# A change to a kernel

A Trainium2 kernel in Tile. Each change is traced through the code before it is run; then its result is given, and at the end why.

## The inputs

From the reference program:

~~~python
D_MODEL = 1024
BATCH = 1
SEQ = 512
DEPTH = 1
N_META = 16
GRID_W = 64
Q_BLOCK = 128
ROPE_THETA = 10000.0
MLA_HEADS = 4
Q_LORA = 256
KV_LORA = 128
NOPE_DIM = 128
ROPE_DIM = 64
V_DIM = 128
QK_DIM = NOPE_DIM + ROPE_DIM
GQA_HEADS = 4
GQA_KV_HEADS = 2
GQA_DIM = 128
AXIAL_HALF = GQA_DIM // 2
MLA_WIDTH = MLA_HEADS * V_DIM
GQA_WIDTH = GQA_HEADS * GQA_DIM
MIX_WIDTH = MLA_WIDTH + GQA_WIDTH
IN_SPLITS = (Q_LORA, KV_LORA, ROPE_DIM, GQA_HEADS * GQA_DIM, GQA_KV_HEADS * GQA_DIM, GQA_KV_HEADS * GQA_DIM)
IN_COLS = sum(IN_SPLITS)
IN_OFFSETS = tuple(int(o) for o in np.cumsum(IN_SPLITS)[:-1])
N_EXPERTS = 32
TOP_K = 4
D_FF = D_MODEL
SWIGLU_LIMIT = 7.0
SWIGLU_ALPHA = 1.702
RMS_EPS = 1e-6
LN_EPS = 1e-5
DEEPNORM_ALPHA = (2.0 * DEPTH) ** 0.25
DEEPNORM_BETA = (8.0 * DEPTH) ** -0.25
CHUNK = 64
N_PREV_CHUNKS = 8
BAND = (N_PREV_CHUNKS + 1) * CHUNK
HEAD_DIM = 64
H_A = 8
H_B = 4
V_DIM_B = 2 * HEAD_DIM
W_A = H_A * HEAD_DIM
QK_B = H_B * 2 * HEAD_DIM
REL_CLIP = 128
def setup_inputs(seed=0):
    out = dict(first_inputs(seed))
    for name, value in second_inputs(seed + 1).items():
        if name != "x":
            out[name + "_2"] = value
    return out
def setup_inputs(seed=0):
    import zlib
    import numpy as np
    out = dict(_drawn_inputs(seed))
    spreads = {}
    factors = {'b_router': 3.862,
     'b_gate_up': 8.0,
     'b_down': 5.836,
     'b_gate_2': 6.491,
     'rel_bias_2': 3.876,
     'lambda_q1_2': 8.0,
     'lambda_k1_2': 8.0,
     'lambda_q2_2': 64.0,
     'lambda_k2_2': 51.616,
     'subln_g_2': 5.459,
     'ln1_b_2': 2.712,
     'ln2_b_2': 2.797}
    for name, (base, spread) in spreads.items():
        noise = np.random.default_rng([zlib.crc32(name.encode()), seed]).standard_normal(out[name].shape)
        drawn = base * np.exp(spread * noise) if base else spread * noise
        out[name] = __import__('jax').numpy.asarray(drawn.astype(out[name].dtype))
    for name, factor in factors.items():
        out[name] = (out[name] * factor).astype(out[name].dtype)
    return out
~~~

## The kernel

This version passes the check below. Parts that the changes do not touch are left out, as marked.

~~~python
from contextlib import ExitStack
import numpy as np
import concourse.bass as bass
import concourse.tile as tile
from concourse import mybir
from concourse._compat import with_exitstack
F32 = mybir.dt.float32
F32R = mybir.dt.float32r
BF16 = mybir.dt.bfloat16
I32 = mybir.dt.int32
U32 = mybir.dt.uint32
AF = mybir.ActivationFunctionType
# ... lines 13 to 16 left out
P = 128
D = 1024
S = 512
NT = S // P
NM = 16
L = S + NM
KD = D // P
# ... lines 24 to 27 left out
PAIR = 20
ALPHA = 2.0 ** 0.25
# ... lines 30 to 39 left out
def _constants():
# ... lines 41 to 68 left out
    for k, v in parts.items():
        off[k] = (o, v.shape[1])
        o += v.shape[1]
# ... lines 72 to 74 left out
class Stream:
    def __init__(self, tc):
        self.nc = tc.nc
        self.src, self.shape = [], []
        self.raw_pools, self.hl_pools = {}, {}
        self.raw, self.hl = {}, {}
        self.on_pool = set()
        self.halves = set()
# ... lines 83 to 85 left out
    def open_raw(self, key, pool, n):
        self.raw_pools[key], self.raw_of[key] = (pool, n), []
    def open_hl(self, key, pool, n):
        self.hl_pools[key], self.hl_of[key] = (pool, n), []
    def add(self, src, a, b):
        self.src.append(src)
        self.shape.append((a, b))
    def _oldest(self, pools, of, done, j):
        best = None
        for key, (_, n) in pools.items():
            if key and j >= self.tail:
                continue
            last = of[key][-n] if len(of[key]) >= n else -1
            if last < done and (best is None or last < best[0]):
                best = (last, key)
# ... lines 101 to 109 left out
    def dma(self, n=1 << 30):
        while self.n_dma < n:
# ... lines 112 to 115 left out
            a, b = self.shape[j]
# ... lines 117 to 122 left out
            if isinstance(s, list):
                w = b // len(s)
                for i, x in enumerate(s):
                    self.nc.sync.dma_start(out=d[:, :, i * w:(i + 1) * w], in_=x)
            elif j in self.halves:
# ... lines 128 to 134 left out
    def split(self, n=1 << 30, ahead=True):
        while self.n_split < n and self._hl_key() is not None:
            for _ in self.split_steps(1):
# ... lines 138 to 140 left out
    def split_steps(self, m, lows=None):
# ... lines 142 to 145 left out
        pool, bufs = self.hl_pools[key]
        a, b = self.shape[j]
        t = self.raw.pop(j)
        hi = pool.tile([P, CH], F32R, tag="whi", bufs=bufs, name="whi")
        lo = pool.tile([P, CH], F32R, tag="wlo", bufs=bufs, name="wlo")
        w = a * b // m
        for i in range(m):
            sl = slice(i * w, (i + 1) * w)
            nc.scalar.activation(out=hi[:, sl], in_=t[:, sl], func=AF.Copy)
            eng = lows[i] if lows else nc.gpsimd if j in self.on_pool else nc.vector
# ... lines 156 to 160 left out
            yield
    def get(self, keep=0, n=1 << 30):
# ... lines 163 to 166 left out
        a, b = self.shape[j]
# ... lines 168 to 174 left out
def bcast_rows(ap, n, offset=0):
    return bass.AP(tensor=ap.tensor, offset=ap.offset + offset, ap=[[0, P], [1, n]])
@with_exitstack
def tile_kernel(ctx: ExitStack, tc: tile.TileContext, a, out, cst):
# ... lines 179 to 182 left out
        return stack.enter_context(tc.tile_pool(name=name, bufs=kw.pop("bufs", 1), **kw))
    keep = open_pool(ctx, "keep")
    main = open_pool(ctx, "main")
    small = open_pool(ctx, "small", bufs=6)
    ps_ = ExitStack()
    ps = [None]
    dram = ctx.enter_context(tc.tile_pool(name="dram", bufs=1, space=DRAM))
    def bank(name="b"):
        return ps[0].tile([P, 512], F32, tag="b", bufs=3, name=name)
    def xbank(name="x"):
        return ps[0].tile([P, 512], F32, tag="x", bufs=1, name=name)
    def dbank(name="s"):
        return ps[0].tile([P, 2, 512], F32, tag="s", bufs=2, name=name)
# ... lines 196 to 200 left out
    st = Stream(tc)
    st.open_raw(0, main, NBUF_RAW)
    st.open_hl(0, main, NBUF_HL)
# ... lines 204 to 219 left out
    def add_expert(stream, e):
        for c in range(2):
            for k in range(0, KD, 2):
# ... lines 223 to 226 left out
        for k in range(0, KD, 2):
# ... lines 228 to 231 left out
    st.halves.update((0, 1))
    st.on_pool.update(j for j in range(2, len(st.src)) if j != 3)
# ... lines 234 to 238 left out
    st.on_pool.update(len(st.src) + j for j in (3, 6, 9, 12))
    for v in range(NE):
# ... lines 241 to 243 left out
        st.on_pool.update(range(len(st.src) - 12, len(st.src)) if v == PAIR else [len(st.src) - 2])
    n_moe = len(st.src)
    st.tail = n_moe
# ... lines 247 to 249 left out
    for j in range(4):
        st.add([w2[:, c + j * P:c + (j + 1) * P].rearrange("(k p) c -> p k c", p=P) for c in (0, 512)], KD, 2 * P)
# ... lines 252 to 254 left out
    st.on_pool.update(range(n2 + 1, len(st.src)))
    for grp in range(2):
        for br_ in range(2):
            for cc in range(2):
                c0 = 3072 + br_ * D + grp * 512 + cc * 256
                add_rows(w2, 0, D, c0, c0 + 256)
        for nm in ("w_branch_a_2", "w_branch_b_2"):
            add_rows(a[nm][0], 0, 512, grp * 512, grp * 512 + 512)
    for c in range(2):
        add_rows(a["w_out_2"][0], 0, D, c * 512, c * 512 + 512, 4)
    for qd in range(4):
        for cc in range(4):
            c0 = qd * 1024 + cc * 256
            add_rows(a["w_ff1_2"][0], 0, D, c0, c0 + 256)
        for c in range(2):
            add_rows(a["w_ff2_2"][0], qd * D, qd * D + D, c * 512, c * 512 + 512, 4)
    cs = keep.tile([P, _LONG], F32, name="cs")
    def const(name):
        o, n = _OFF[name]
        return cs[:, o:o + n]
# ... lines 275 to 288 left out
    def pow_mhalf(dst, n, w):
        nc.gpsimd.tensor_tensor(out=dst, in0=dst, in1=mhalf[:n, :w], op=ALU.pow)
    def mm3(o, lh, ll, rh, rl, start, stop):
        nc.tensor.matmul(o, ll, rh, start=start, stop=False)
        nc.tensor.matmul(o, lh, rl, start=False, stop=False)
        nc.tensor.matmul(o, lh, rh, start=False, stop=stop)
# ... lines 295 to 300 left out
    def transposes(dst, src_cols, n):
        for j, s in enumerate(src_cols):
            nc.tensor.transpose(dst[:, j, :n], s, ident[:n, :n])
    def four(b):
        return b.rearrange("p (k n) -> p k n", k=4)
    def flat(b):
        return b.rearrange("p k n -> p (k n)")
    def rows_ln(*args, **kw):
        for _ in ln_steps(*args, **kw):
            pass
    def ln_steps(x, g, b, dst, n=P, eps=1e-5, stats=None, add=None, cut=1):
        stt = small.tile([P, 2, 6], F32, tag="bnst", name="bnst") if stats is None else stats
        mv = small.tile([P, 2], F32, tag="bnmv", name="bnmv")
        rs = small.tile([P, 1], F32, tag="bnrs", name="bnrs")
        for j in range(2 if stats is None else 0):
            nc.vector.bn_stats(out=stt[:n, j], in_=x[:, j * 512:(j + 1) * 512])
        nc.vector.bn_aggr(out=mv[:n], in_=stt[:n])
        nc.vector.tensor_scalar(out=rs[:n], in0=mv[:n, 1:2], scalar1=eps, scalar2=None, op0=ALU.add)
        pow_mhalf(rs[:n], n, 1)
        for c in range(cut):
            sl = (slice(None), slice(c * D // cut, (c + 1) * D // cut))
            nc.vector.scalar_tensor_tensor(out=x[sl], in0=x[sl], scalar=mv[:n, 0:1], in1=g[:n][sl], op0=ALU.subtract, op1=ALU.mult)
            if add:
                nc.scalar.mul(x[sl], x[sl], rs[:n])
                yield
                add.tensor_tensor(out=dst[sl], in0=x[sl], in1=b[:n][sl], op=ALU.add)
            else:
                nc.vector.scalar_tensor_tensor(out=dst[sl], in0=x[sl], scalar=rs[:n], in1=b[:n][sl], op0=ALU.mult, op1=ALU.add)
    b1 = ctx.enter_context(ExitStack())
    mla0 = open_pool(b1, "mla0")
    qa = mla0.tile([P, 2, 2, S], F32R, tag="u1", name="qa")
    mT_h = mla0.tile([P, 2, L], F32R, name="mT_h")
    mT_l = mla0.tile([P, 2, L], F32R, name="mT_l")
    c1 = mla0.tile([P, 5, 64], F32, name="c1")
    s1 = mla0.tile([P, 5, 64], F32, name="s1")
    go = mla0.tile([P, 8], F32, name="go")
    gq = ExitStack()
    gqp = open_pool(gq, "gqp")
# ... lines 339 to 346 left out
    hT_h = pa.tile([P, KD, L], F32R, name="hT_h")
    hT_l = pa.tile([P, KD, L], F32R, name="hT_l")
    zr_ = ExitStack()
    zr = open_pool(zr_, "zr", side="right")
    z0 = [zr.tile([P, 512], F32, tag="z0", bufs=3, name="z0") for _ in range(3)]
# ... lines 352 to 356 left out
    g_bc = pln.tile([P, D], F32, name="g_bc")
    b_bc = pln.tile([P, D], F32, name="b_bc")
    xs = [pln.tile([P, D], F32, tag="xin", bufs=4, name="xin") for _ in range(NT)]
    xs.append(z34.rearrange("p a b -> p (a b)"))
    nc.sync.dma_start(out=xs[0], in_=a["x"][0, 0:P])
    nc.sync.dma_start(out=g_bc, in_=bcast_rows(a["ln_emb_g"], D))
    nc.sync.dma_start(out=b_bc, in_=bcast_rows(a["ln_emb_b"], D))
# ... lines 364 to 381 left out
    def h_norm(i):
        n = P if i < NT else NM
        x = xs[i][:n]
        rows_ln(x, g_bc, b_bc, x, n)
# ... lines 386 to 389 left out
    def h_turn(i):
        n = P if i < NT else NM
        x = xs[i][:n]
        for j in range(2):
            b = four(tbank())
            transposes(b, [x[:, (4 * j + k) * P:(4 * j + k + 1) * P] for k in range(4)], n)
            sl = (slice(None), slice(4 * j, 4 * j + 4), slice(i * P, i * P + n))
# ... lines 397 to 399 left out
    def project(i, acc, c0, w, chunk, ks, passes=(0, 1, 2)):
        n = P if i < NT else NM
        for kk in ks:
            sl = (slice(None), kk, slice(i * P, i * P + n))
            for p in passes:
                nc.tensor.matmul(acc[:n, c0:w], (hT_l, hT_h, hT_h)[p][sl], chunk[(0, 0, 1)[p]][:, kk % 4, c0:w],
                                 start=kk == 0 and p == 0, stop=kk == KD - 1 and p == 2)
# ... lines 407 to 411 left out
        acc = psz.tile([P, 512], F32, tag="zm" if i % 2 else "z", bufs=1, name="z")
# ... lines 413 to 428 left out
    def project_kv(i, ks):
        if i not in accs:
            accs[i] = psz.tile([P, 512], F32, tag="zk" if i < NT else "zm", bufs=4 if i < NT else 1, name="zk")
        project(i, accs[i], 0, 512, ckv, ks)
# ... lines 433 to 436 left out
    for _ in steps:
        pass
    h_norm(1)
    for _ in st.split_steps(2, (nc.gpsimd, nc.gpsimd)):
# ... lines 441 to 472 left out
    def rope_rows(src, cos, sin, H, W, out_, pool, n=P, between=lambda: None):
# ... lines 474 to 485 left out
    def latent_rows():
        ss = [small.tile([P, 2], F32, tag="ss2", name="ss2") for _ in range(5)]
# ... lines 488 to 497 left out
        yield
# ... lines 499 to 507 left out
    def latent_turn(i):
        n, z = (P if i < NT else NM), z0[i]
        k0 = 0 if i < NT else 2
        b = four(tbank())
        for k in range(k0, 4):
            nc.tensor.transpose(b[:, k, :n], z[:n, k * P:(k + 1) * P], ident[:n, :n])
        sl = (slice(None), slice(0, 2), slice(i * P, i * P + n))
# ... lines 515 to 518 left out
    def qk_rows(i, acc, H, tab, key):
# ... lines 520 to 522 left out
        ss = small.tile([P, 4], F32, tag="ss", name="ss")
# ... lines 524 to 529 left out
        def finish():
# ... lines 531 to 533 left out
            yield
        return finish()
    def q_turn(i):
        b = four(bank("tr") if ps[0] else tbank())
        r = rot["q", i]
        transposes(b, [r[:, h * P:(h + 1) * P] for h in range(4)], P)
        sl = slice(i * P, (i + 1) * P)
        evac_split(b, qT_h[:, :, sl], qT_l[:, :, sl])
    def k_turn(h):
        b = four(tbank())
# ... lines 544 to 557 left out
    for _ in steps:
# ... lines 559 to 593 left out
    ps[0] = open_pool(ps_, "ps", space=PSUM)
    def attention(pool, order, s_terms, v_of, finish, first=None):
# ... lines 596 to 598 left out
        def scores(j):
            s = dbank("sc")
            terms = s_terms(*units[j])
            for c in range(2):
                o = s[:, c, :L // 2]
                sl = slice(c * (L // 2), (c + 1) * (L // 2))
                for m, (lh, ll, rh, rl) in enumerate(terms):
                    mm3(o, lh, ll, rh[:, sl], rl[:, sl], m == 0, m == len(terms) - 1)
            return s[:, :, :L // 2]
        def exps(j, sv):
            mx = small.tile([P, 1], F32, tag="mx", name="mx")
            nc.vector.tensor_reduce(out=mx, in_=sv, axis=AX.XY, op=ALU.max, negate=True)
            pr = pool.tile([P, L], F32, tag="pr", bufs=4, name="pr")
            den = small.tile([P, 1], F32, tag="den", name="den")
# ... lines 613 to 618 left out
        def turn(j):
# ... lines 620 to 624 left out
            b = four(bank("pt"))
            pr, _ = probs.pop(j)
# ... lines 627 to 641 left out
        def accum(j):
# ... lines 643 to 650 left out
            for k in range(NT + 1):
# ... lines 652 to 654 left out
                mm3(o, vh, vl, ph, pl, k == 0, k == NT)
# ... lines 656 to 658 left out
        for j in range(N + 3):
            if first and j in first:
                first[j]()
# ... lines 662 to 674 left out
        for g in late:
            for _ in g:
                pass
    def finisher(pool, oT_h, oT_l, sqs, g0):
        started = set()
        def finish(pairs, o):
            (h0, p0), (h1, _) = pairs
            parts = []
            for (h, p), w in (((h0, 0), S),) if h0 == h1 else (((h0, p0), S // 2), ((h1, p0), S // 2)):
                sl = slice(p * w, (p + 1) * w)
                so = slice(0, w) if h == h0 else slice(w, S)
# ... lines 686 to 690 left out
            yield 1
            for src, hi, lo, g in parts:
                nc.vector.scalar_tensor_tensor(out=lo, in0=src, scalar=g, in1=hi.bitcast(F32), op0=ALU.mult, op1=ALU.subtract)
            if h0 == h1:
                dst, terms = sqs, [sq]
            else:
                dst, terms = sqs[:, p0 * S // 2:(p0 + 1) * S // 2], [sq[:, :S // 2], sq[:, S // 2:]]
            new = not started & {p for _, p in pairs}
            started.update(p for _, p in pairs)
            terms = terms if new else [dst] + terms
            if len(terms) == 1:
                nc.scalar.copy(dst, terms[0])
            else:
                nc.vector.tensor_tensor(out=dst, in0=terms[0], in1=terms[1], op=ALU.add)
            for x in terms[2:]:
                nc.vector.tensor_tensor(out=dst, in0=dst, in1=x, op=ALU.add)
        return finish
    def token_rms(sqs):
# ... lines 709 to 711 left out
        r = small.tile([P, NT], F32, tag="trms", name="trms")
# ... lines 713 to 720 left out
    res = [pb.tile([P, D], F32, tag="resg", bufs=4, name="resg") for _ in range(NT)]
    for t in range(NT):
        nc.sync.dma_start(out=res[t], in_=h_d[t * P:(t + 1) * P])
    def g_terms(h, t):
        sl = slice(t * P, (t + 1) * P)
        return [(qT_h[:, h, sl], qT_l[:, h, sl], kT_h[:, h // 2], kT_l[:, h // 2])]
    def g_v(h, kt, n):
        sl = (slice(0, n), kt, slice((h // 2) * P, (h // 2 + 1) * P))
        return v_h[sl], v_l[sl]
    gp = {}
    def g_proj(c, t, ks):
        if (c, 0) not in gp:
            s0, s1_ = dbank(), dbank()
            for u, o in enumerate((s0[:, 0], s1_[:, 0], s0[:, 1], s1_[:, 1])):
                gp[c, u] = o
            gp["w"] = st.get(n=9)
        wh, wl = gp["w"]
        for k in ks:
            sl = (slice(None), k, slice(t * P, (t + 1) * P))
            mm3(gp[c, t], oT_h[sl], oT_l[sl], wh[:, k], wl[:, k], k == 0, k == 3)
# ... lines 741 to 745 left out
    for c in range(2):
        for t in range(NT):
            g_proj(c, t, range(4) if c or t > 1 else (3,))
            if c == 0 and t == 0:
                rg = token_rms(sqs)
                for u in range(NT):
                    nc.scalar.mul(res[u], res[u], ALPHA)
# ... lines 753 to 778 left out
    wh, wl = st.get()
    wh4 = wh.rearrange("p k (h c) -> p k h c", h=4)
    wl4 = wl.rearrange("p k (h c) -> p k h c", h=4)
    qrot = []
    for t in range(NT):
        b = bank("qr")[:, :256].rearrange("p (h c) -> p h c", h=4)
        for k in range(2):
            sl = (slice(None), k, slice(t * P, (t + 1) * P))
            mm3(b, qa[:, 0][sl], qa[:, 1][sl], wh4[:, k, :, P:], wl4[:, k, :, P:], k == 0, k == 1)
# ... lines 788 to 792 left out
        for k in range(2):
            mm3(b, wh4[:, k, h, :P], wl4[:, k, h, :P], qa[:, 0, k], qa[:, 1, k], k == 0, k == 1)
        evac_scaled(b, mq_h[:, h], mq_l[:, h], SM)
    wh, wl = st.get()
    wh4 = wh[:, 0].rearrange("p (h c) -> p h c", h=4)
    wl4 = wl[:, 0].rearrange("p (h c) -> p h c", h=4)
    for j in range(2):
        b = dbank("kn")
        for u in range(2):
            h = 2 * j + u
            mm3(b[:, u], wh4[:, h, :P], wl4[:, h, :P], mT_h[:, 0, :S], mT_l[:, 0, :S], True, True)
        evac_split(b, mk_h[:, 2 * j:2 * j + 2, :S], mk_l[:, 2 * j:2 * j + 2, :S])
    bm = xbank("knm")
    for h in range(4):
        mm3(bm[:, h * NM:(h + 1) * NM], wh4[:, h, :P], wl4[:, h, :P], mT_h[:, 0, S:], mT_l[:, 0, S:], True, True)
    evac_split(bm[:, :4 * NM].rearrange("p (h n) -> p h n", h=4), mk_h[:, :, S:], mk_l[:, :, S:])
    for j in range(2):
        b = four(bank("tr"))
# ... lines 811 to 814 left out
    for i in (0, 2, 4):
        b = dbank("vm") if i < NT else bank("vm").unsqueeze(1)
        for u in range(2 if i < NT else 1):
            n = P if i < NT else NM
            sl = (slice(None), 0, slice((i + u) * P, (i + u) * P + n))
            mm3(b[:n, u].rearrange("p (h c) -> p h c", h=4), mT_h[sl], mT_l[sl], wh4[:, :, P:], wl4[:, :, P:], True, True)
        e = min(i + 2, 5)
        evac_split(b[:n, :e - i], mv_h[:n, i:e], mv_l[:n, i:e])
    def m_terms(h, t):
        sl = slice(t * P, (t + 1) * P)
        pr = slice(64 * (h % 2), 64 * (h % 2) + 64)
        return [(mr_h[pr, h // 2, sl], mr_l[pr, h // 2, sl], mT_h[pr, 1], mT_l[pr, 1]),
                (mq_h[:, h, sl], mq_l[:, h, sl], mk_h[:, h], mk_l[:, h])]
    def m_v(h, kt, n):
        sl = (slice(0, n), kt, slice(h * P, (h + 1) * P))
        return mv_h[sl], mv_l[sl]
    oT_h = mla0.tile([P, 4, S], F32R, tag="u1", name="oTm_h")
    chunks = []
    first_acc = []
    def m_proj(acc, t, cs_, ks):
        sl = slice(t * P, (t + 1) * P)
        for c in cs_:
            for k in ks:
                mm3(acc[:, c], oT_h[:, k, sl], oT_l[:, k, sl], chunks[c][0][:, k], chunks[c][1][:, k], k == 0, k == 3)
    def early_proj(c):
        if c == 0:
            first_acc.append(dbank("op"))
        chunks.append(st.get(keep=c))
# ... lines 843 to 852 left out
    xr = open_pool(xr_, "xr", side="right")
# ... lines 854 to 857 left out
    res = [pd.tile([P, D], F32, tag="resm", bufs=4, name="resm") for _ in range(NT)]
    g_bc = pd.tile([P, D], F32, name="g1_bc")
    b_bc = pd.tile([P, D], F32, name="b1_bc")
    wr = pd.tile([P, KD, NE], F32, name="wr")
# ... lines 862 to 864 left out
    for t in range(NT):
        nc.sync.dma_start(out=res[t], in_=h_d[t * P:(t + 1) * P])
        if t == 0:
            nc.sync.dma_start(out=g_bc, in_=bcast_rows(a["ln1_g"], D))
            nc.sync.dma_start(out=b_bc, in_=bcast_rows(a["ln1_b"], D))
# ... lines 870 to 876 left out
    bw = xr.tile([P, CH], F32, tag="raw", bufs=2, name="bw")
    bw_b, bw_h, bw_l = bw[:, :768], bw[:, 768:1536].bitcast(F32R), bw[:, :768].bitcast(F32R)
    for q in range(4):
        pr = slice(q * NE, (q + 1) * NE)
        nc.sync.dma_start(out=bw[pr, :512], in_=a["b_gate_up"][0][:, q * 512:(q + 1) * 512])
        nc.sync.dma_start(out=bw[pr, 512:768], in_=a["b_down"][0][:, q * 256:(q + 1) * 256])
    def expert_biases():
# ... lines 884 to 888 left out
        for i, part in enumerate((bw_h, bw_l)):
            for q in range(4):
                pr = slice(q * NE, (q + 1) * NE)
                r0 = q // 2 * 64 + i * NE
                dst = bstk[r0:r0 + NE].bitcast(F32)
                nc.sync.dma_start(out=dst[:, q % 2 * 512:(q % 2 + 1) * 512], in_=part[pr, :512].bitcast(F32))
                nc.sync.dma_start(out=dst[:, 1024 + q % 2 * 256:1280 + q % 2 * 256], in_=part[pr, 512:768].bitcast(F32))
    st.open_raw(1, xr, 2)
    st.dma(st.n_dma + 1)
    def proj_tile(t):
        if t == 0:
            acc = first_acc[0]
        else:
            acc = dbank("op")
            m_proj(acc, t, range(2), range(3))
            yield acc
        m_proj(acc, t, range(2), (3,))
        yield acc
    def proj_all(t):
        return list(proj_tile(t))[-1]
    def norm_tile(t, acc):
        r = res[t]
        stats = small.tile([P, 2, 6], F32, tag="bnst", name="bnst")
        for c in range(2):
            h = r[:, c * 512:(c + 1) * 512]
            nc.vector.scalar_tensor_tensor(out=h, in0=acc[:, c], scalar=rm[:, t:t + 1], in1=h, op0=ALU.mult, op1=ALU.add)
            nc.vector.bn_stats(out=stats[:, c], in_=h)
        rows_ln(r, g_bc, b_bc, r, stats=stats, add=nc.gpsimd if t < NT - 1 else None, cut=1 if t < NT - 1 else 2)
# ... lines 917 to 930 left out
    def turn_h1(t):
        r = res[t]
        h1T[t] = pd.tile([P, KD, P], F32, tag="h1T", bufs=2, name="h1T")
        d = dbank("trh") if t == NT - 1 else None
        for j in range(2):
            b = four(bank("trh") if d is None else d[:, j])
# ... lines 937 to 939 left out
    def logits(t):
# ... lines 941 to 943 left out
        for k in range(KD):
            nc.tensor.matmul(b, h1T[t][:, k], wr[:, k], start=k == 0, stop=k == KD - 1)
        return b
    def choose(t, b):
        nc.vector.tensor_tensor(out=lg[:, t], in0=b, in1=br_bc, op=ALU.add)
        nc.vector.max(out=top[:, t], in_=lg[:, t])
        nmx = small.tile([P, 1], F32, tag="mx", name="nmx")
        den = small.tile([P, 1], F32, tag="den", name="den")
# ... lines 952 to 964 left out
        for j, s in enumerate((pid[:, 4 * t:4 * t + 4], ghi[:, t].bitcast(F32), glo[:, t])):
# ... lines 966 to 971 left out
    def places(t, b):
        sl = slice(4 * t, 4 * t + 4)
# ... lines 974 to 981 left out
    def table_out(b, n, c0):
        sl = slice(c0, c0 + n)
# ... lines 984 to 986 left out
    acc = proj_all(0)
    rm = token_rms(sqs)
    norm_tile(0, acc)
    acc = proj_all(1)
# ... lines 991 to 993 left out
    acc = proj_all(2)
# ... lines 995 to 1001 left out
    acc = next(steps)
# ... lines 1003 to 1022 left out
    st.open_raw(3, pe, 4)
    st.dma()
    def further_slots():
# ... lines 1026 to 1034 left out
        def turned(dst, src, n):
            nc.vector.tensor_copy(out=dst[:, :NE - n], in_=src[:, n:])
            nc.vector.tensor_copy(out=dst[:, NE - n:], in_=src[:, :n])
# ... lines 1038 to 1045 left out
        yield
# ... lines 1047 to 1058 left out
        yield
# ... lines 1060 to 1065 left out
        yield
# ... lines 1067 to 1070 left out
        for tb in (order, sxf, gate[:, :NE]):
# ... lines 1072 to 1080 left out
            yield
# ... lines 1082 to 1085 left out
        yield
# ... lines 1087 to 1098 left out
        slot = rt.tile([P, 16], F32, name="slot")
        nc.vector.scalar_tensor_tensor(out=slot, in0=jq, scalar=-128.0, in1=pos, op0=ALU.mult, op1=ALU.add)
        yield
# ... lines 1102 to 1104 left out
        for j, s in enumerate((pid, ghi.bitcast(F32).rearrange("p t k -> p (t k)"), glo.rearrange("p t k -> p (t k)"))):
            nc.gpsimd.tensor_tensor(out=rv[:, :, j, :NOV], in0=voh, in1=s.unsqueeze(2).to_broadcast([P, 16, NOV]), op=ALU.mult)
        yield
        for t in range(NT):
            sl = slice(4 * t, 4 * t + 4)
            nc.vector.tensor_tensor(out=soh[:, sl], in0=iota.unsqueeze(1).to_broadcast([P, 4, P]), in1=slot[:, sl].unsqueeze(2).to_broadcast([P, 4, P]), op=ALU.is_equal)
            if t % 2:
                yield
# ... lines 1113 to 1120 left out
        yield
# ... lines 1122 to 1125 left out
    def block2_constants():
# ... lines 1127 to 1130 left out
        for j, nm in enumerate(("lambda_q1_2", "lambda_k1_2", "lambda_q2_2", "lambda_k2_2")):
# ... lines 1132 to 1136 left out
        for _ in range(12):
            yield
# ... lines 1139 to 1151 left out
        yield
# ... lines 1153 to 1156 left out
        yield
# ... lines 1158 to 1170 left out
    def x_to_T():
        xh = pe.tile([P, KD, P], F32R, tag="xh", bufs=2, name="xh")
        xl = pe.tile([P, KD, P], F32R, tag="xl", bufs=2, name="xl")
        for j in range(2):
            b = four(bank("trx"))
# ... lines 1176 to 1178 left out
    def bias(acc, half, c, s):
        for n in range(2):
            pr = slice(half[n] * 64, half[n] * 64 + 64)
            nc.tensor.matmul(acc[:, n], s[pr].to_broadcast([64, P]), bstk[pr, c[n]:c[n] + 512], start=True, stop=False)
    def rows2(accs, xs, get, ks, last):
        wh, wl = get()
        for u, sx in enumerate(xs):
            acc = accs(u)
            for k in range(2):
                for n in range(2):
                    sl = slice(n * 512, (n + 1) * 512)
                    mm3(acc[:, n], sx[0][:, ks + k], sx[1][:, ks + k], wh[:, k, sl], wl[:, k, sl], False, last and k == 1)
# ... lines 1191 to 1203 left out
    def act_to_T(ac, at, c):
        b = four(bank("tra"))
        transposes(b, [ac[:, k * P:(k + 1) * P] for k in range(4)], P)
        evac_split(b, at[0][:, 4 * c:4 * c + 4], at[1][:, 4 * c:4 * c + 4])
    def expert(xs, get, s, cols, mid, aside=lambda: None):
        T = range(len(cols))
        ats = [[pe.tile([P, KD, P], F32R, tag=f"at{i}", name="at") for i in range(2)]]
# ... lines 1211 to 1219 left out
        for c in range(2):
            accs = sums("gu", (c, c), (0, 512))
            for q in range(4):
                while len(xs) < len(cols):
# ... lines 1224 to 1227 left out
                if c == 0 and q == 1 and len(cols) == 1:
                    mid()
                aside()
            for u in T:
                if (u, c) == (1, 1):
                    ats.append([pe.tile([P, KD, P], F32R, tag=tag, bufs=2, name="at") for tag in ("xh", "xl")])
# ... lines 1234 to 1236 left out
        for q in range(4):
# ... lines 1238 to 1240 left out
            if q == 2 and len(cols) > 1:
                mid()
            rows2(accs, ats, get, 2 * q, q == 3)
        for u, (gcol, scol) in enumerate(cols):
# ... lines 1245 to 1248 left out
    tiles = list(range(NE))
# ... lines 1250 to 1270 left out
    consts2 = block2_constants()
    def aside():
        if more.gi_frame is None:
            if v > 8:
                next(consts2, 0)
            return
        if next(more, 0) == 0:
            rt_.close()
            xt[0] = open_pool(x_, "xt", side="right")
            st.open_raw(2, xt[0], 1)
            st.open_hl(1, xt[0], 1)
            st.limit = n_moe + 5
    xt = [None]
    for v in range(NE):
        mine, xs = xs, []
        def mid():
            x = next_turn()
            if len(mine) < (2 if v == PAIR else 1):
                return x
            if x:
                xs.append(x)
        cols = [v, NE] if v == PAIR else [v]
        expert(mine, st.get, sel[:, v:v + 1], [(gate[:, c:c + 1], sidx[:, c:c + 1]) for c in cols], mid, aside)
    n_ov = nc.values_load(eidi[0:1, NOV:NOV + 1], min_val=0, max_val=NOV)
    with tc.If(n_ov > 1):
        with tc.For_i(1, n_ov, 1) as i:
# ... lines 1297 to 1299 left out
            ga = pe.tile([P, 1], F32, name="ga")
            sl_ = pe.tile([P, 1], F32R, name="sl_")
            nc.vector.tensor_copy(out=gi, in_=gidx[:, bass.ds(i + NE, 1)])
            nc.vector.tensor_copy(out=si, in_=sidx[:, bass.ds(i + NE, 1)])
            nc.vector.tensor_copy(out=ga, in_=gate[:, bass.ds(i + NE, 1)])
            nc.vector.tensor_scalar(out=sl_, in0=eidf[:, bass.ds(i, 1)], scalar1=pm, scalar2=None, op0=ALU.is_equal)
            gather(gi)
            xs = [x_to_T()]
            st2 = Stream(tc)
            st2.open_raw(0, xr, 2)
            st2.open_hl(0, xt[0], 1)
            add_expert(st2, lambda: e_i)
            expert(xs, st2.get, sl_, [(ga, si)], lambda: None)
    e_.close()
    x_.close()
    xr_.close()
    stk_.close()
    ps_.close()
    ps2_ = ExitStack()
    ps2 = open_pool(ps2_, "ps2", bufs=2, space=PSUM)
    def bk(tag, name="bk"):
        return ps2.tile([P, 512], F32, tag=tag, name=name)
    bx = open_pool(ctx, "bx")
    xT = [bx.tile([P, KD, S], F32R, tag=f"xT{i}", name="xT") for i in range(2)]
# ... lines 1324 to 1326 left out
    g_bc = pc.tile([P, D], F32, name="g2_bc")
    b_bc = pc.tile([P, D], F32, name="b2_bc")
    def combine(t):
# ... lines 1330 to 1332 left out
        src = pairs_d[t * 4 * P:(t + 1) * 4 * P].rearrange("(p k) d -> p k d", k=4)
        if t == 0:
            for k in (2, 3, 0, 1):
                nc.sync.dma_start(out=pr[:, k], in_=src[:, k])
            nc.sync.dma_start(out=g_bc, in_=bcast_rows(a["ln2_g"], D))
            nc.sync.dma_start(out=b_bc, in_=bcast_rows(a["ln2_b"], D))
# ... lines 1339 to 1341 left out
    def adds(t):
        pr, hr = loaded[t]
        nc.gpsimd.tensor_tensor(out=pr[:, 2], in0=pr[:, 2], in1=pr[:, 3], op=ALU.add)
        nc.vector.scalar_tensor_tensor(out=hr, in0=hr, scalar=ALPHA, in1=pr[:, 0], op0=ALU.mult, op1=ALU.add)
        nc.vector.tensor_tensor(out=hr, in0=hr, in1=pr[:, 1], op=ALU.add)
        nc.vector.tensor_tensor(out=hr, in0=hr, in1=pr[:, 2], op=ALU.add)
    def norm2(t, **kw):
        hr = loaded[t][1]
        steps = ln_steps(hr, g_bc, b_bc, hr, **kw)
        next(steps, 0)
        return steps
    def to_xT(r, t):
        for j in range(2):
            b = four(bk("t"))
            transposes(b, [r[:, (4 * j + k) * P:(4 * j + k + 1) * P] for k in range(4)], P)
            sl = (slice(None), slice(4 * j, 4 * j + 4), slice(t * P, (t + 1) * P))
            evac_split(b, xT[0][sl], xT[1][sl])
    def rows_times(acc, t, x, chunks, k0=0):
        sl = slice(t * P, (t + 1) * P)
        w = chunks[0][0].shape[2]
        for kk in range(KD):
            wh, wl = chunks[kk // 4]
            mm3(acc[:, :w], x[0][:, kk, sl], x[1][:, kk, sl], wh[:, kk % 4], wl[:, kk % 4], kk == 0, kk == KD - 1)
    loaded = [combine(0), combine(1)]
    chunks = [st.get(), st.get(keep=1)]
    accs = []
    def project_v(t):
        to_xT(loaded[t][1], t)
        accs.append(bk("p" if t % 2 else "o"))
        rows_times(accs[t], t, xT, chunks)
    def va_out(t):
        evac_split(accs[t], va[0][:, t], va[1][:, t])
    adds(0)
# ... lines 1375 to 1392 left out
    st.limit = 1 << 30
# ... lines 1394 to 1406 left out
    def proj_a(j):
        wh, wl = st.get()
        for u in range(2):
            b = bk("p")
            for k in range(KD):
                mm3(b, wh[:, k, u * P:(u + 1) * P], wl[:, k, u * P:(u + 1) * P], xT[0][:, k], xT[1][:, k], k == 0, k == KD - 1)
                if k < KD - 1:
                    yield
# ... lines 1415 to 1419 left out
            yield
    vb = {}
    rows_b = {}
    def proj_b(h):
        chunks = [st.get(), st.get(keep=1)]
        rows = rows_b[h] = []
        for t in range(NT):
            b = bk("p")
            sl = slice(t * P, (t + 1) * P)
            for k in range(KD):
                wh, wl = chunks[k // 4]
                mm3(b[:, :384], xT[0][:, k, sl], xT[1][:, k, sl], wh[:, k % 4], wl[:, k % 4], k == 0, k == KD - 1)
                if k == 3 and t == NT - 1:
                    st.release()
                if k % 2:
                    yield
# ... lines 1436 to 1445 left out
            for i, (u, w) in enumerate(((t1, cb), (t2, sb), (t1, sb), (t2, cb))):
# ... lines 1447 to 1450 left out
            if t == 0 and h:
                yield from turn_b(h - 1)
    def turn_b(h):
        rows = rows_b.pop(h)
        for u in range(2):
            b = four(bk("p"))
# ... lines 1457 to 1462 left out
            yield
        done.add(("b", h))
    def scores(q, off, t):
        W = (t + 1) * P
        pr = slice(off, off + 64)
        sl = slice(t * P, (t + 1) * P)
        s = bk("s")
        mm3(s[:, :W], q[0][pr, sl], q[1][pr, sl], q[2][pr, :W], q[3][pr, :W], True, True)
        return s
    def exps(s, t, add, tag, bufs):
        W = (t + 1) * P
        e = pt_.tile([P, S], F32, tag=tag, bufs=bufs, name="e")
        mx = small.tile([P, 1], F32, tag="mx", name="mx")
        den = small.tile([P, 1], F32, tag="den" + tag, name="den")
# ... lines 1477 to 1482 left out
        src = bass.AP(tensor=r2_d.tensor, offset=r2_d.offset + 640 * h, ap=[[1, P], [1, S]])
# ... lines 1484 to 1495 left out
    def mm_exps(u, s):
        kind, h, t = u
        add = state["bias", h] if kind == "a" else mask
        state["e", u] = [exps(x, t, add, "e" if i == 0 else "e2", 3 if i == 0 else 2) for i, x in enumerate(s)]
# ... lines 1500 to 1512 left out
    def turn(u):
        _, h, t = u
# ... lines 1515 to 1517 left out
        b = four(bk("t"))
# ... lines 1519 to 1524 left out
    def low(u, b):
        _, h, t = u
        pt = state["pt", u]
        nc.vector.tensor_tensor(out=pt[1][:, :t + 1, t % 2], in0=b[:, :t + 1], in1=pt[0][:, :t + 1, t % 2].bitcast(F32), op=ALU.subtract)
    def a_out(u):
        _, h, t = u
# ... lines 1531 to 1533 left out
        if t == 1:
            state["o"] = bk("o")
        o = state["o"]
        js = slice((h // 2) * P, (h // 2 + 1) * P)
        for k in range(t + 1):
            c = 1 if k == t else 0
            mm3(o[:, (t - 1 + c) * P:(t + 1) * P], va[0][:, k, js], va[1][:, k, js],
                pt[0][:, k, c:].rearrange("p u n -> p (u n)"), pt[1][:, k, c:].rearrange("p u n -> p (u n)"), k == 0, k == t)
        if t == NT - 1:
            pr = slice(64 * (h % 2), 64 * (h % 2) + 64)
            evac_split(o[pr], oa[pr, 0, h // 2], oa[pr, 1, h // 2])
    def b_out(u):
        _, h, t = u
        pt = state.pop(("pt", u))
        o = bk("o")
        for k in range(t + 1):
            mm3(o[:, :P], pt[0][:, k, t % 2], pt[1][:, k, t % 2], vb[h][0][:, k], vb[h][1][:, k], k == 0, k == t)
        jk = pt_.tile([P, P], F32, tag="jk", bufs=1, name="jk")
        ss = small.tile([P, 1], F32, tag="ss3", name="ss3")
# ... lines 1553 to 1556 left out
    def b_rows(u):
        _, h, t = u
# ... lines 1559 to 1562 left out
    def b_turn(u):
        _, h, t = u
        if t < NT - 1:
            return
        b = four(bk("t"))
# ... lines 1568 to 1573 left out
    for _ in proj_a(0):
        pass
    state["bias", 0] = bias_tile(raw)
    done = set()
    def fillers():
        for p in range(1, 4):
            yield from proj_a(p)
            done.add(("a", p))
        for h in range(4):
            yield from proj_b(h)
        for _ in range(4):
            yield
        yield from turn_b(3)
    fill = fillers()
    def run_fill(n):
        for _ in range(n):
# ... lines 1590 to 1592 left out
    for j in range(N + 6):
        u = units[j] if j < N else None
        n_fill = 5 - j % 2 if j >= 31 else 3 if j % 4 == 0 or j > 28 else 2
        if u:
            kind, h, t = u
            key = (kind, h if kind == "b" else h // 2)
            while key not in done and key != ("a", 0):
# ... lines 1600 to 1626 left out
    mT = [pg.tile([P, KD, S], F32R, name=f"mT{i}") for i in range(2)]
    for grp in range(2):
        sig = {}
        for br_ in range(2):
            for cc in range(2):
                wh, wl = st.get()
                for u in range(2):
                    j = grp * 4 + cc * 2 + u
                    b = bk("p" if u else "s")
                    for k in range(KD):
                        mm3(b, wh[:, k, u * P:(u + 1) * P], wl[:, k, u * P:(u + 1) * P], xT[0][:, k], xT[1][:, k], k == 0, k == KD - 1)
# ... lines 1638 to 1640 left out
        for br_ in range(2):
            wh, wl = st.get()
            src = (oa[:, 0], oa[:, 1]) if br_ == 0 else ob_
            for u in range(4):
                j = grp * 4 + u
                b = bk("o" if u % 2 else "t")
                for k in range(4):
                    mm3(b, wh[:, k, u * P:(u + 1) * P], wl[:, k, u * P:(u + 1) * P], src[0][:, k], src[1][:, k], k == 0, k == 3)
                s = sig[br_, j]
                nc.vector.tensor_tensor(out=s, in0=s, in1=b, op=ALU.mult)
                if br_:
                    nc.vector.tensor_tensor(out=s, in0=s, in1=sig[0, j], op=ALU.add)
                    evac_split(s, mT[0][:, j], mT[1][:, j])
    xr = bx.tile([P, NT, D], F32, tag="m1", name="xr")
    pn_ = ExitStack()
    pn = open_pool(pn_, "pn")
    g_bc = pn.tile([P, D], F32, name="g3_bc")
    b_bc = pn.tile([P, D], F32, name="b3_bc")
    for t in range(NT):
        nc.sync.dma_start(out=xr[:, t], in_=x1_d[t * P:(t + 1) * P])
    nc.sync.dma_start(out=g_bc, in_=bcast_rows(a["ln1_g_2"], D))
    nc.sync.dma_start(out=b_bc, in_=bcast_rows(a["ln1_b_2"], D))
    def add_ln(x, wt, first, done):
        stats = [small.tile([P, 2, 6], F32, tag="st4", bufs=4, name="st4") for _ in range(NT)] if done else None
        for c in range(2):
            chunks = [st.get(), st.get(keep=1)]
            for t in range(NT):
                acc = bk("p" if t % 2 else "s")
                rows_times(acc, t, x, chunks)
                r = xr[:, t, c * 512:(c + 1) * 512]
                nc.vector.scalar_tensor_tensor(out=r, in0=r, scalar=ALPHA if first else 1.0, in1=acc, op0=ALU.mult, op1=ALU.add)
                if done:
                    nc.vector.bn_stats(out=stats[t][:, c], in_=r)
                    if c:
                        done(t, stats[t])
    x3 = []
    def norm3(t, stats):
        if not x3:
            x3.extend(bx.tile([P, KD, S], F32R, tag=f"xT{i}", name="xT") for i in range(2))
            xT[:] = x3
        rows_ln(xr[:, t], g_bc, b_bc, xr[:, t], stats=stats)
        if t:
            to_xT(xr[:, t - 1], t - 1)
    add_ln(mT, None, True, norm3)
    pn_.close()
    m_.close()
    pf = open_pool(ctx, "pf")
    g_bc = pf.tile([P, D], F32, name="g4_bc")
    b_bc = pf.tile([P, D], F32, name="b4_bc")
    nc.gpsimd.dma_start(out=g_bc, in_=bcast_rows(a["ln2_g_2"], D))
    nc.gpsimd.dma_start(out=b_bc, in_=bcast_rows(a["ln2_b_2"], D))
    fT = [pf.tile([P, KD, S], F32R, name=f"fT{i}") for i in range(2)]
    def ff1(b, wh, wl, u, sl):
        for k in range(KD):
            mm3(b[:, sl], wh[:, k, u * P:(u + 1) * P], wl[:, k, u * P:(u + 1) * P], xT[0][:, k, sl], xT[1][:, k, sl], k == 0, k == KD - 1)
    def norm4(t, stats):
        rows_ln(xr[:, t], g_bc, b_bc, xr[:, t], stats=stats)
        nc.sync.dma_start(out=out[0, t * P:(t + 1) * P], in_=xr[:, t])
    for qd in range(4):
        for cc in range(4):
            wh, wl = st.get()
            bs = [bk("t" if u else "o") for u in range(2)]
            if qd == 0 and cc == 0:
                for u in range(2):
                    ff1(bs[u], wh, wl, u, slice(0, 3 * P))
                to_xT(xr[:, NT - 1], NT - 1)
                parts = slice(3 * P, S)
            else:
                parts = slice(0, S)
            for u in range(2):
                j = 2 * cc + u
                ff1(bs[u], wh, wl, u, parts)
                r = pf.tile([P, S], F32, tag="rl", bufs=2, name="rl")
                q = pf.tile([P, S], F32, tag="rq", bufs=2, name="rq")
                nc.scalar.activation(out=r, in_=bs[u], func=AF.Relu)
                nc.vector.tensor_tensor(out=q, in0=r, in1=r, op=ALU.mult)
                evac_split(q, fT[0][:, j], fT[1][:, j])
        add_ln(fT, None, qd == 0, norm4 if qd == 3 else None)
    ps2_.close()
_INS = [
    "x", "meta_tokens", "ln_emb_g", "ln_emb_b", "w_in", "g_q_a", "w_q_b", "g_kv_a", "w_kv_b", "g_q_gqa",
    "g_k_gqa", "g_o_mla", "g_o_gqa", "w_o", "ln1_g", "ln1_b", "w_router", "b_router", "w_gate_up", "b_gate_up",
    "w_down", "b_down", "ln2_g", "ln2_b", "positions_2", "w_in_2", "b_gate_2", "rel_bias_2", "lambda_q1_2",
    "lambda_k1_2", "lambda_q2_2", "lambda_k2_2", "subln_g_2", "w_branch_a_2", "w_branch_b_2", "w_out_2",
    "ln1_g_2", "ln1_b_2", "w_ff1_2", "w_ff2_2", "ln2_g_2", "ln2_b_2",
]
def kernel(**inputs):
    import concourse.bacc as _bacc
# ... lines 1729 to 1731 left out
    for name in _INS:
        v = np.ascontiguousarray(inputs[name])
        arrays[f"in_{name}_dram"] = v
        args[name] = nc.dram_tensor(f"in_{name}_dram", v.shape, mybir.dt.from_np(v.dtype), kind="ExternalInput").ap()
    arrays["in_constants_dram"] = _CST
    cst = nc.dram_tensor("in_constants_dram", _CST.shape, F32, kind="ExternalInput").ap()
# ... lines 1738 to 1742 left out
~~~

## The check

Each version is built for the chip and then run in the instruction-level simulator with its race detector on. The run must end, and the outputs must be finite and agree with the reference within bounds. A version can fail by a data race, a semaphore race, a deadlock, NaN or inf, wrong values, a read of memory that it has not written, or a refusal by the build. The simulator fills memory that was never written with NaN and refuses most reads of bytes that still belong to an earlier tile. Tile gives a tile its slot at its first write; tiles of one tag take their slots in the order in which the code first writes them, while other ready work may be reordered; a deadlock over slots is found when the kernel is built.

## Change 1, to the kernel above

~~~diff
--- before.py
+++ after.py
@@ -1277,8 +1277,7 @@
         if next(more, 0) == 0:
             rt_.close()
             xt[0] = open_pool(x_, "xt", side="right")
-            st.open_raw(2, xt[0], 1)
-            st.open_hl(1, xt[0], 1)
+            st.open_raw(2, xt[0], 3)
             st.limit = n_moe + 5
     xt = [None]
     for v in range(NE):
@@ -1307,7 +1306,7 @@
             xs = [x_to_T()]
             st2 = Stream(tc)
             st2.open_raw(0, xr, 2)
-            st2.open_hl(0, xt[0], 1)
+            st2.open_hl(0, main, 3)
             add_expert(st2, lambda: e_i)
             expert(xs, st2.get, sl_, [(ga, si)], lambda: None)
     e_.close()
~~~

### Trace

1. The diff, hunk by hunk.
   - Hunk 1: `st.open_raw(2, xt[0], 1)` becomes 3, and `st.open_hl(1, xt[0], 1)` goes. Pool `xt` loses tags `whi`/`wlo` and has three `raw` buffers.
   - Hunk 2: `st2.open_hl(0, xt[0], 1)` becomes `st2.open_hl(0, main, 3)`. The dynamic loop's split chunks share tags `whi`/`wlo` of `main` with `st`.

2. Space in `xt`. A `raw` tile and a `whi` or `wlo` tile all hold CH four-byte elements. Before: 1 raw + 1 hi + 1 lo = 3 tiles. After: 3 raw. The byte count is equal. In `main`, the tags exist already through `st.open_hl(0, main, NBUF_HL)`. The definition of `NBUF_HL` is left out. With the value 3, `bufs=3` adds nothing. Block 2 holds two chunks through `keep=1` and splits another ahead, which is consistent with 3 but does not prove it.

3. Does any reader still expect `hl` key 1? `_oldest` walks `pools.items()`, and the only printed opening of that key is the removed line. `hl_of[key]` is made by `open_hl`, so no stale key remains. Key 2 of raw keeps its name and only its count changes. The test `len(of[key]) >= n` with n = 3 allows three outstanding chunks, matching `bufs` 3 if the left-out DMA lines pass n as `split_steps` does.

4. Can tail chunks land in `xt` and outlive `x_.close()`? `if key and j >= self.tail: continue` bars keys 1, 2 and 3 for j >= n_moe. So all `xt` raw tiles hold expert chunks, which are split before their `get`. They are dead at the close.

5. Which `main` split slots are occupied when the dynamic loop starts? Take three slots. At the `get` of chunk n_moe-1, a slot is eligible only if `last < done`. The slot of n_moe-1 is still current, so at most two others may take n_moe and n_moe+1. These are read by `chunks = [st.get(), st.get(keep=1)]` after the loop and stay live across it. The third frees once the matmuls of n_moe-1 end. Exact updates of `done` in `get` are left out.

6. In the earlier version, chunk n_moe-1 could sit in `xt` hl while all three `main` slots held tail chunks. With key 1 removed that state is unreachable, given step 5's accounting. Hunk 1 and hunk 2 therefore belong together.

7. Does one free slot suffice for `st2`, which counts three? The trip emits splits of chunks 0, 1, 2 and then the matmuls of chunk 0. Chunk 0 takes the free slot. Chunk 1's `activation` waits for a slot. The matmuls of chunk 0 read only `whi`/`wlo` 0 and x, so they are ready and can be scheduled ahead of that waiting write. Their end frees the slot for chunk 1. In a middle trip, chunk 6 follows chunk 5 the same way, and the last, chunk 11, likewise. `rows2` performs one `get()` and finishes with it before the next, so no two chunks must be live together. The old code ran this loop with one hl slot.

8. That rests on a slot being chosen from whichever is free at first write. If slots went strictly in ring order, `st2` chunk 1 or 2 would wait for n_moe, read only after the loop, and the build would find a cycle. Slot choice at first write from a free pool points away from a ring.

9. Raw side of `st2`: `open_raw(0, xr, 2)` is unchanged. Key 1 of `st` in `xr` holds no tail chunk. Raw 2 waits for the split of raw 0, which has its slot first. No cross wait between `raw` and `whi` closes a cycle.

10. Data order: `whi` and `wlo` tiles in `main` are ordinary tiles, so reuse waits on the matmuls' releases, and no semaphore is written by hand. `nc.scalar.activation` and the low subtraction write SBUF with the same types as before, so operands remain legal. Values are unchanged because only locations move.

11. Weighing: the riskiest access is `st2`'s write of `whi` in `main` while tail chunks n_moe and n_moe+1 live there. It is closed by `last < done` plus the removal of key 1, leaving one slot. The remaining risk is a slot deadlock at build, if the tail fills all of `main` or slots rotate, with a smaller risk from `NBUF_HL` differing from 3. The forecast is a pass with moderate confidence.

Verdict before the run: it passes the check (chance of passing: 60 in 100).

### Result

The version deadlocked.

~~~text
DeadlockException: Deadlock detected!
Tile whi_12655 (needed by I-12601, BassTileConditionalBlock from kernel.py::1294) is waiting for a slot of tag 'whi' (without tag= or offset=, a tile's tag is its name) of pool 'main' (bufs=3); only 2 of that tag's slots are held (by whi_12544, whi_12563), but this control-flow block can't start until as many are free as its body uses.
If the tiles on a line above must be live at the same time, raise bufs= for their tag or give some of them another tag.
  line 1738, in kernel: with tile.TileContext(nc) as tc:
~~~

## Trying a fix

The message says that the conditional block at line 1294, `with tc.If(n_ov > 1):`, waits for `whi` slots of `main` (bufs=3). Two are held, by whi_12544 and whi_12563, most likely tail chunks n_moe and n_moe+1. Their readers come after the block, so neither slot can be released before it. That leaves one slot. A control-flow block starts only when the slots for all the tiles that its body itself first writes are free, and `st2.open_hl(0, main, 3)` lets the body spread over more than one. Step 7's chunk-by-chunk reuse of one free slot therefore never begins. The `wlo` tag has the same shape. The body needs split slots that no tail chunk can hold. The three `raw` tiles of `xt` are dead after the last expert, so their space can supply these.

~~~diff
--- before.py
+++ after.py
@@ -1291,4 +1291,6 @@
         cols = [v, NE] if v == PAIR else [v]
         expert(mine, st.get, sel[:, v:v + 1], [(gate[:, c:c + 1], sidx[:, c:c + 1]) for c in cols], mid, aside)
+    x_.close()
+    xt[0] = open_pool(x_, "xo", side="right")
     n_ov = nc.values_load(eidi[0:1, NOV:NOV + 1], min_val=0, max_val=NOV)
     with tc.If(n_ov > 1):
@@ -1307,5 +1309,5 @@
             st2 = Stream(tc)
             st2.open_raw(0, xr, 2)
-            st2.open_hl(0, main, 3)
+            st2.open_hl(0, xt[0], 1)
             add_expert(st2, lambda: e_i)
             expert(xs, st2.get, sl_, [(ga, si)], lambda: None)
~~~

`xo` holds one `whi` and one `wlo`, two tiles where `xt` held three, and only the dynamic loop uses them. The block then waits for expert chunks alone, all read before it, while `main` keeps the tail chunks. `xt` keeps its three raw buffers during the experts. The new risks are a left-out user of `x_`, or a pool above `xt` on the right side that forbids the early close; the printed closing order makes both unlikely. Chance of passing: 85 in 100.

The patched version passed the check.

The run confirms that the block starts once its split tiles have slots that no tail chunk holds; it was a simulator run, not one on a chip. The patch cures the fault. The three raw buffers of `xt` stay during the experts, but the loop's splits no longer use `main` and have one slot per tag, so that part of the change is given up. That `x_` has no left-out user was a guess.

## Why change 1 failed

The message states the deciding rule: a control-flow block "can't start until as many are free as its body uses". The need is the body's whole need of a tag, and a tile that is written before the block and has to be read after it cannot give its slot back in time.

Before the change, `st2.open_hl(0, xt[0], 1)` protected the loop. Its body needed one slot of a pool from which `if key and j >= self.tail: continue` keeps tail chunks, and the expert chunks there are finished before the block.

On a chip. The build stops while the instructions are being ordered, so no program exists and nothing reaches a chip.

The trace in hindsight. Step 7 went wrong: "Does one free slot suffice for `st2`, which counts three?" It let chunk 0 take the free slot and later chunks take it in turn, as if the body's tiles claimed slots one by one as the body ran. The slots for the tiles that the body itself first writes must be free before the block starts. Step 5 had already expected two tail chunks to "stay live across it", with three slots assumed. Set against the three that `st2` may use, the one left should have warned of the failure.

Step 7's closing support, "The old code ran this loop with one hl slot", compared unlike cases: there the body used one slot of a pool with no tail chunk in it.

Step 8 named a build cycle, but through ring order, and dismissed it; the real one needs no ring. Step 6's concern, a `main` filled by three tail chunks, did not decide the case: with two of the three slots held the block already cannot start. Step 11 inherited "leaving one slot" as safe.

To carry over. When a change moves tiles of a conditional or dynamic loop body into a pool shared with outside code, count the slots per tag that the body uses, and count those left after the tiles written before the block and read after it have taken theirs. The whole need of slots for the tiles that the body itself first writes must be free at the block's start, even if the body could run on fewer slots.
